# A change to a kernel

A Trainium2 kernel in raw Bass. Each change is traced through the code before it is run; then its result is given, and at the end why.

## The inputs

From the reference program:

~~~python
D_MODEL = 1024
BATCH = 1
SEQ = 256
DEPTH = 2
N_MIXERS = 2
N_ATTN_LAYERS = (DEPTH + 1) // 2
N_HGRN_LAYERS = DEPTH // 2
DILATED_GROUPS = ((128, 1), (512, 4), (2048, 16))
N_GROUPS = len(DILATED_GROUPS)
ATTN_HEADS = 8
ATTN_HEAD_DIM = D_MODEL // ATTN_HEADS
ATTN_WIDTH = ATTN_HEADS * ATTN_HEAD_DIM
NUM_BUCKETS = 32
MAX_DISTANCE = 2048
HGRN_HEADS = 8
HGRN_KDIM = 128
HGRN_VDIM = D_MODEL // HGRN_HEADS
HGRN_FWD = HGRN_HEADS * HGRN_KDIM
HGRN_CHUNK = 64
FFN_HIDDEN = ((8 * D_MODEL // 3 + 255) // 256) * 256
RMS_EPS = 1e-6
kernel_name = "hybrid_dilated_attn_hgrn2_swiglu_adaln"
_drawn_inputs = setup_inputs
def setup_inputs(seed: int = 0) -> dict:
    key = jax.random.key(seed)
    ks = jax.random.split(key, 20)
    f32 = jnp.float32
    def nrm(k, shape, fan_in, mult=1.0):
        return jax.random.normal(k, shape, f32) * (mult * fan_in ** -0.5)
    def gain(k, shape):
        return 1.0 + 0.05 * jax.random.normal(k, shape, f32)
    return {
        "x": jax.random.normal(ks[0], (BATCH, SEQ, D_MODEL), f32),
        "c": jax.random.normal(ks[1], (BATCH, D_MODEL), f32),
        "rel_bias": 0.5 * jax.random.normal(ks[2], (NUM_BUCKETS, N_GROUPS * ATTN_HEADS), f32),
        "ada_w": nrm(ks[3], (DEPTH, D_MODEL, 6 * D_MODEL), D_MODEL, 0.5),
        "ada_b": 0.02 * jax.random.normal(ks[4], (DEPTH, 6 * D_MODEL), f32),
        "norm_mix": gain(ks[5], (DEPTH, D_MODEL)),
        "norm_ffn": gain(ks[6], (DEPTH, D_MODEL)),
        "attn_w_qkv": nrm(ks[7], (N_ATTN_LAYERS, D_MODEL, N_GROUPS * 3 * ATTN_WIDTH), D_MODEL),
        "attn_w_out": nrm(ks[8], (N_ATTN_LAYERS, ATTN_WIDTH, D_MODEL), ATTN_WIDTH),
        "attn_q_gain": gain(ks[9], (N_ATTN_LAYERS, N_GROUPS, ATTN_HEAD_DIM)),
        "attn_k_gain": gain(ks[10], (N_ATTN_LAYERS, N_GROUPS, ATTN_HEAD_DIM)),
        "hgrn_w_in": nrm(ks[11], (N_HGRN_LAYERS, D_MODEL, 2 * HGRN_FWD + 2 * D_MODEL), D_MODEL),
        "hgrn_w_out": nrm(ks[12], (N_HGRN_LAYERS, D_MODEL, D_MODEL), D_MODEL),
        "hgrn_gnorm": gain(ks[13], (N_HGRN_LAYERS, HGRN_VDIM)),
        "hgrn_lower_bounds": jax.random.normal(ks[14], (DEPTH, HGRN_FWD), f32),
        "ffn_w1": nrm(ks[15], (DEPTH, D_MODEL, FFN_HIDDEN), D_MODEL),
        "ffn_w3": nrm(ks[16], (DEPTH, D_MODEL, FFN_HIDDEN), D_MODEL),
        "ffn_w2": nrm(ks[17], (DEPTH, FFN_HIDDEN, D_MODEL), FFN_HIDDEN),
    }
def setup_inputs(seed=0):
    import zlib
    import numpy as np
    out = dict(_drawn_inputs(seed))
    spreads = {}
    factors = {'norm_mix': 4.039,
     'attn_q_gain': 8.0,
     'attn_k_gain': 8.0,
     'hgrn_gnorm': 5.375,
     'hgrn_lower_bounds': 3.429,
     'norm_ffn': 3.932}
    for name, (base, spread) in spreads.items():
        noise = np.random.default_rng([zlib.crc32(name.encode()), seed]).standard_normal(out[name].shape)
        drawn = base * np.exp(spread * noise) if base else spread * noise
        out[name] = __import__('jax').numpy.asarray(drawn.astype(out[name].dtype))
    for name, factor in factors.items():
        out[name] = (out[name] * factor).astype(out[name].dtype)
    return out
~~~

## The kernel

This version passes the check below. Parts that the changes do not touch are left out, as marked.

~~~python
from contextlib import ExitStack
import numpy as np
import concourse.bass as bass
from concourse import mybir
ALU = mybir.AluOpType
ACT = mybir.ActivationFunctionType
AX_X = mybir.AxisListType.X
F32 = mybir.dt.float32
F32R = mybir.dt.float32r
I32 = mybir.dt.int32
P = 128
SEQ = 256
D = 1024
KC = D // P
T = SEQ // P
HEADS = 8
GROUPS = ((128, 1), (512, 4), (2048, 16))
NG = len(GROUPS)
BUCKETS = 32
# ... lines 20 to 29 left out
PAIRS = HEADS // 2
QU = 9
ADA_COLS = D
FIRST = 8
# ... lines 34 to 39 stand in the diff
M_FFN0 = M_OUT0 + 4
M_IN = M_FFN0 + 3 * NF
# ... lines 42 to 57 left out
    rows = np.zeros((NG, NG * HEADS), np.float32)
# ... lines 59 to 62 left out
    masks = [np.eye(P, dtype=np.int32)]
# ... lines 64 to 68 left out
    return np.concatenate(masks, axis=1)
def gh(level):
    return 1 << (level - 1)
def hybrid_trunk(nc, a, out):
    TABLE = 2 * P + P - 1
    GH = NG * HEADS
    with ExitStack() as ctx:
        def sb(name, shape, dt=F32):
            return ctx.enter_context(nc.sbuf_tensor(name, shape, dt))
        def sem(name):
            return ctx.enter_context(nc.semaphore(name))
        bank = [ctx.enter_context(nc.psum_tensor(f"bank{i}", [P, 512], F32)) for i in range(8)]
# ... lines 81 to 83 left out
        ada_w = sb("ada_w", [P, ADA_RING, ADA_COLS])
        acc = sb("acc", [P, 2, ADA_COLS])
        x = sb("x", [P, T, D])
        hT_hi = sb("hT_hi", [P, KC, SEQ], F32R)
        hT_lo = sb("hT_lo", [P, KC, SEQ], F32R)
        oT_hi = sb("oT_hi", [P, KC, SEQ], F32R)
        oT_lo = sb("oT_lo", [P, KC, SEQ], F32R)
        gate = sb("gate", [P, 2, D])
# ... lines 92 to 97 stand in the diff
        mod_b = sb("mod_b", [P, 2, 2, KC])
        lb = sb("lb", [P, 2, KC])
        lbd = sb("lbd", [P, KC])
        small = sb("small", [P, 64])
# ... lines 102 to 104 left out
        def part(at, shape):
            v = arena[:, at:at + int(np.prod(shape))]
            if len(shape) > 1:
                names = "abcd"[:len(shape)]
                v = v.rearrange(f"p ({' '.join(names)}) -> p {' '.join(names)}",
                                **{k: n for k, n in zip(names, shape)})
# ... lines 111 to 117 stand in the diff
        qkn = part(9216, [2, T * 512])
        prob = part(11264, [768])
        probT = part(12032, [768])
        bias = part(12800, [2, NG, SEQ])
        rel3 = qkn[0:NG * BUCKETS + NG, 0, 0:GH]
        tabw = qkn[0:NG * BUCKETS + NG, 0, 64:64 + TABLE]
        tabT = qkn[0:GH, 0, 512:512 + TABLE]
# ... lines 125 to 137 left out
        masks = sb("masks", [P, (LEVELS + 1) * P // 2], I32)
        def hidT(v, n):
            return v[:, 2 * (n % 2):2 * (n % 2) + 2, :]
        scratch = nc.dram_tensor("bias_rows", (GH, TABLE), F32, kind="Internal").ap()
        raw_in = [sem(f"raw_in{i}") for i in range(RAW)]
# ... lines 143 to 155 stand in the diff
            yres_t y_first newton
            r_nat r_tr r_tev r_fg r_k r_ln r_G r_D r_E r_q r_mm r_A r_zero r_X r_o r_oev r_osq r_ored r_oln r_orstd
# ... lines 158 to 160 left out
        def cols_of(w, c0, n, k0, nk):
            return w.rearrange("(k p) n -> p k n", p=P)[:, k0:k0 + nk, c0:c0 + n]
# ... lines 163 to 168 stand in the diff
                    return [(cols_of(w, col(2, 2), 256, 0, 8), 8, 0, 256)]
# ... lines 170 to 172 left out
            if M_IN <= m < M_OUT1:
                c, j = divmod(m - M_IN, 2)
                first = [1024, 0, 2048, 1536, 512, 2560, 3072, 3584][c]
# ... lines 176 to 192 left out
        def hidden_after(r):
            kind, j = ffn_step(r)
# ... lines 195 to 199 left out
        def load_bias(sp, h):
            if h >= 2:
                sp.wait_ge(s["att_nm"], 2 * (h - 1))
            skewed = bass.AP(scratch.tensor, h * TABLE, [[1, P], [HEADS * TABLE, NG], [1, SEQ]])
# ... lines 204 to 209 stand in the diff
                sp.dma_start(rows[r0:r0 + nr, :], src).then_inc(s["rows_in"], 16)
            for g in range(NG):
                sp.wait_ge(s["pool_setup"], 4)
                sp.dma_start(rel3[g * BUCKETS:(g + 1) * BUCKETS, g * HEADS:(g + 1) * HEADS],
                             a["rel_bias"][:, g * HEADS:(g + 1) * HEADS]).then_inc(s["rel_in"], 16)
# ... lines 215 to 234 stand in the diff
            for t in range(T):
                sp.wait_ge(s["res"], 4 * 3 + 2 * (t + 1))
                sp.dma_start(out[0, t * P:(t + 1) * P, :], x[:, t]).then_inc(s["out_done"], 16)
            sp.wait_ge(s["out_done"], 16 * T)
        @block.gpsimd
        def _(pool):
            pool.memset(ident[:], 0.0).then_inc(s["pool_setup"], 1)
# ... lines 242 to 265 stand in the diff
                pool.dma_start(ada_w[:, n % ADA_RING], a["ada_w"][layer, k * P:(k + 1) * P, b * ADA_COLS:(b + 1) * ADA_COLS]
# ... lines 267 to 284 left out
            for half in range(2):
                for level in range(1, LEVELS + 1):
# ... lines 287 to 297 stand in the diff
            return J - 1 if J > LATE else J
        def probs(J):
            return (part(9216, [384]), part(9600, [384])) if second(J) else (prob, probT)
# ... lines 301 to 308 left out
        def _(pe):
# ... lines 310 to 327 left out
            def norm_t(q, t):
# ... lines 329 to 331 left out
                for g in range(2):
                    for k in range(4):
                        c = (4 * g + k) * P
                        mm = nc.tensor.transpose(bank[4 + 2 * t + g][:, k * P:(k + 1) * P], xn[:, t, c:c + P], ident[:])
                    mm.then_inc(s["xn_tr"], 1)
            def first_units(q, m, dst):
                for t in range(T):
                    for j in range(2):
                        if q and (t, j) == (0, 1):
                            norm_t(q, 1)
                        pe.wait_ge(s["xn_lo"], 4 * q + 2 * t + j + 1)
                        unit(m + j, hT_hi, hT_lo, 4, 4 * j, 512, dst, j == 0, j == 1, tiles=(t,))
# ... lines 344 to 352 stand in the diff
                src = acc[:, blk % 2, :]
                if kind == "row":
                    mm = nc.tensor.matmul(bank[b][:], ones[:], src[:, half:half + 512], start=True, stop=True)
                else:
                    for j in range(kind):
# ... lines 358 to 393 stand in the diff
                pr, hh, qt = J // 4, J // 2 % 2, 1 - J % 2
                pe.wait_ge(s["qk_tev"], 6 * (pr + 1))
# ... lines 396 to 400 left out
                for g in range(NG):
                    dst = score_bank(J)[:, g * w:(g + 1) * w] if (g + 1) * w <= 512 else bank[5][:, 0:w]
# ... lines 403 to 414 left out
            def att_values(J):
# ... lines 416 to 427 left out
                mm.then_inc(s["att_pv"], 1)
            def qkv_extra(m):
                pr, j = divmod(m, QU)
                if pr >= 1:
# ... lines 432 to 434 left out
                    if j % 2 == 0 and j > 0:
# ... lines 436 to 447 stand in the diff
            Y = [[bank[0], bank[1]], [bank[2], bank[3]]]
            def out_tile(v, t):
                unit(M_OUT0 + v, oT_hi, oT_lo, 2, 2 * v, 512, Y, v == 0, False, tiles=(t,))
            pe.wait_ge(s["v_ev"], 2 * PAIRS)
            pe.wait_ge(s["qk_norm"], 3 * PAIRS)
# ... lines 453 to 616 left out
        def _(act):
            count = {}
            def copy(dst, src):
                return nc.scalar.activation(dst, src, ACT.Copy)
            def round_unit(m):
                if m >= UNITS:
                    return
                act.wait_ge(raw_in[m % RAW], need[m])
                if m >= SPL:
                    act.wait_ge(s["pe_unit"], m - SPL + 1)
                copy(whi[:, m % SPL, :], raw[:, m % RAW, :]).then_inc(s["rounded"], 1)
            def ada_row(r):
                blk, _, half = TASKS[r]
                layer, what = divmod(blk, ADA_BLOCKS)
                act.wait_ge(s["ada_red"], r + 1)
                dst = late_gate if (layer, what) == (1, 5) else gate[:, what // 5, :]
                copy(dst[:, half:half + 512], bank[7][:]).then_inc(s["ada_ev"], 1)
            def rsqrt(dst, src, ln_sem, out_sem, n, scale):
                nc.scalar.activation(dst, src, ACT.Ln, bias=eps[:, 0:1], scale=scale).then_inc(s[ln_sem], 1)
                act.wait_ge(s[ln_sem], n + 1)
                nc.scalar.activation(dst, dst, ACT.Exp, scale=-0.5).then_inc(s[out_sem], 1)
            def norm_stats(q, t):
                if q:
# ... lines 640 to 646 stand in the diff
                nc.scalar.activation(junk, x[:, t], ACT.Square, accum_out=small[:, t:t + 1]
                                     ).then_inc(s["xn_ssq"], 1)
                act.wait_ge(s["xn_ssq"], 2 * q + t + 1)
                rsqrt(small[:, 2 + t:3 + t], small[:, t:t + 1], "xn_ln", "xn_rstd", 2 * q + t, 1.0 / D)
            def norm_round(q, t):
# ... lines 652 to 687 stand in the diff
            def qk_rsqrt(n):
                act.wait_ge(s["qk_red"], n + 1)
                if n:
                    act.wait_ge(s["qk_norm"], n)
                rsqrt(small[:, 16:24], small[:, 8:16], "qk_ln", "qk_rstd", n, 1.0 / P)
            def qk_evac(n, which):
                pr, g = divmod(n, 3)
                act.wait_ge(s["qk_tr"], 2 * n + which + 1)
# ... lines 696 to 702 stand in the diff
                                     ).then_inc(s["qk_tev"], 1)
            def v_evac(pr, c):
                n = 5 * pr + 3 + c
# ... lines 706 to 712 stand in the diff
                i.then_inc(s["v_ev"], 1)
            def att_exp(J):
# ... lines 715 to 717 left out
                nc.scalar.activation(pr_, pr_, ACT.Exp, bias=stat(J, 2), accum_out=stat(J, 3)).then_inc(s["att_p"], 1)
# ... lines 719 to 728 left out
            def att_out(J):
                h, qt = J // 2, 1 - J % 2
                act.wait_ge(s["att_pv"], J + 1)
# ... lines 732 to 741 stand in the diff
                        att_out(J - 1)
                    if j % 2 == 0 and j < 8:
# ... lines 744 to 757 stand in the diff
            att_exp(LATE)
# ... lines 759 to 816 left out
            def rec_out(half):
# ... lines 818 to 822 left out
                for t in range(T):
                    copy(rV[:, t, half * 512:(half + 1) * 512], bank[6 + t][:]).then_inc(s["r_oev"], 1)
# ... lines 825 to 828 left out
            def rec_out_round(half, t):
                act.wait_ge(s["r_otr"], 2 * half + t + 1)
                nc.scalar.activation(oT_hi[:, 4 * half:4 * half + 4, t * P:(t + 1) * P],
                                     bank[6 + t][:].rearrange("p (h t) -> p h t", t=P), ACT.Copy,
                                     scale=cols[:, GNORM0:GNORM0 + 1]).then_inc(s["r_ohi"], 1)
            def rec_transposed(n):
# ... lines 835 to 840 stand in the diff
                i.then_inc(s["r_tev"], 1)
# ... lines 842 to 899 left out
        def _(dve):
            def fp(v):
                return v.bitcast(F32)
            def split_unit(m):
                if m >= UNITS:
                    return
                dve.wait_ge(s["rounded"], m + 1)
                nc.vector.tensor_tensor(wlo[:, m % SPL, :], raw[:, m % RAW, :], fp(whi[:, m % SPL, :]), ALU.subtract
                                        ).then_inc(s["split"], 1)
            def ada_op(n):
                blk, k = divmod(n, KC)
                if n < 2 * KC:
                    w = first_w[n % FIRST]
                    dve.wait_ge(first_in[n % FIRST], 16 * (n // FIRST + 1))
                else:
                    w = ada_w[:, n % ADA_RING]
# ... lines 916 to 931 stand in the diff
            def ada_evac(r, b=7):
                blk, kind, half = TASKS[r]
# ... lines 934 to 943 stand in the diff
                    dst = late_gate if (layer, what) == (1, 5) else gate[:, what // 5, :]
                    i = nc.vector.tensor_copy(dst[:, half:half + 512], bank[b][:])
# ... lines 946 to 949 left out
                i.then_inc(s["ada_ev"], 1)
            def scale_gain(layer, sub, src, c=0, n=KC):
                first = NORM0 + (2 * sub + layer) * KC + c
                g = cols[:, first:first + n]
                return nc.vector.scalar_tensor_tensor(out=mod_a[:, layer, sub, c:c + n], in0=src, scalar=1.0, in1=g,
                                                      op0=ALU.add, op1=ALU.mult)
            done = [0]
            def refine(y, ss, n, c, inv):
                v, w = small[:, c:c + n], small[:, c + n:c + 2 * n]
                nc.vector.tensor_scalar(v, ss, -0.5 * inv, -0.5 * EPS, ALU.mult, ALU.add)
                nc.vector.tensor_tensor(w, y, y, ALU.mult).then_inc(s["newton"], 1)
                dve.wait_ge(s["newton"], done[0] + 1)
                nc.vector.tensor_tensor(w, w, v, ALU.mult).then_inc(s["newton"], 1)
                dve.wait_ge(s["newton"], done[0] + 2)
                nc.vector.scalar_tensor_tensor(out=y, in0=w, scalar=1.5, in1=y, op0=ALU.add, op1=ALU.mult
                                               ).then_inc(s["newton"], 1)
                dve.wait_ge(s["newton"], done[0] + 3)
                done[0] += 3
            def norm_scale(q, t):
                dve.wait_ge(s["xn_rstd"], 2 * q + t + 1)
                refine(small[:, 2 + t:3 + t], small[:, t:t + 1], 1, 4 + 2 * t, 1.0 / D)
                nc.vector.tensor_scalar(xn[:, t], x[:, t], small[:, 2 + t:3 + t], None, ALU.mult
                                        ).then_inc(s["xn_s"], 1)
            def norm_affine(q, t):
                layer, sub = q // 2, q % 2
                dve.wait_ge(s["xn_tr"], 4 * q + 2 * t + 1)
                for kc in range(4):
                    i = nc.vector.tensor_scalar(hT[:, kc, t * P:(t + 1) * P], bank[4 + 2 * t][:, kc * P:(kc + 1) * P],
                                                mod_a[:, layer, sub, kc:kc + 1], mod_b[:, layer, sub, kc:kc + 1],
                                                ALU.mult, ALU.add)
                i.then_inc(s["xn_aff"], 1)
            def norm_rest(q, t):
                for g in range(2):
                    dve.wait_ge(s["xn_hi"], 4 * q + 2 * t + g + 1)
                    v = lambda y: y[:, 4 * g:4 * g + 4, t * P:(t + 1) * P]
                    nc.vector.tensor_tensor(v(hT_lo), v(hT), fp(v(hT_hi)), ALU.subtract).then_inc(s["xn_lo"], 1)
# ... lines 986 to 997 left out
            def residual(q, last_unit, blocks):
                g = gate[:, 0, :] if q % 2 == 0 else (gate[:, 1, :] if q == 1 else late_gate)
                for b in blocks:
# ... lines 1001 to 1005 left out
                    cut = slice(c * 512, (c + 1) * 512)
                    n = 4 * q + b
                    if n >= 2:
                        dve.wait_ge(s["res"], n - 1)
# ... lines 1010 to 1045 stand in the diff
                    dve.wait_ge(s["qk_rstd"], n)
                nc.vector.tensor_reduce(small[:, 8:16], sq[:, :, :].rearrange("p t (h d) -> p (t h) d", d=P), AX_X,
                                        ALU.add).then_inc(s["qk_red"], 1)
            def qk_normalise(n):
                dve.wait_ge(s["qk_rstd"], n + 1)
                if n >= 2:
                    dve.wait_ge(s["qk_tr"], 2 * (n - 1))
# ... lines 1053 to 1059 stand in the diff
                                                bank[b + t][:].rearrange("p (h d) -> p h d", d=P), r, ALU.mult)
                i.then_inc(s["qk_norm"], 1)
# ... lines 1062 to 1093 left out
            def att_out(J):
                h, qt = J // 2, 1 - J % 2
                dve.wait_ge(s["ot_hi"], J + 1)
                cut = slice(qt * P, (qt + 1) * P)
                nc.vector.tensor_tensor(oT_lo[:, h, cut], out_bank(J)[:, ::-1], fp(oT_hi[:, h, cut]), ALU.subtract
                                        ).then_inc(s["ot_ev"], 1)
            def qkv_extra(m):
                pr, j = divmod(m, QU)
                J = 4 * (pr - 1) + j // 2
                if pr >= 1 and j % 2 == 0 and j > 0:
# ... lines 1104 to 1118 stand in the diff
                    ada_evac(r)
            split_unit(M_OUT0 + AHEAD)
# ... lines 1121 to 1138 left out
            def ffn(f, base):
                q = 2 * f + 1
                boundary(q, base - 1)
                for r in range(3 * NF):
# ... lines 1143 to 1155 left out
                    if jt is not None:
                        n = NF * f + jt
                        dve.wait_ge(s["f_hi"], n + 1)
                        nc.vector.tensor_tensor(hidT(oT_lo, n), bank[6][:].rearrange("p (k t) -> p k t", k=2),
                                                fp(hidT(oT_hi, n)), ALU.subtract).then_inc(s["f_lo"], 1)
# ... lines 1161 to 1168 left out
            nc.vector.memset(Am, 0.0).then_inc(s["r_zero"], 1)
# ... lines 1170 to 1175 stand in the diff
                    cut = slice(h * SEQ, (h + 1) * SEQ)
                    i = nc.vector.tensor_scalar(forget[:, cut], rk[half][:, cut], lb[:, 1, c:c + 1],
# ... lines 1178 to 1180 left out
                nc.vector.tensor_scalar(rk[half], forget, -1.0, 1.0, ALU.mult, ALU.add).then_inc(s["r_k"], 1)
# ... lines 1182 to 1279 left out
                rec_out_rest(1, t)
# ... lines 1281 to 1302 stand in the diff
    return [(half, 2 * (step - first) + i) for i in range(2)] if first <= step < first + 5 else []
# ... lines 1304 to 1324 left out
~~~

## The check

Each version is built for the chip and then run in the instruction-level simulator with its race detector on. The run must end, and the outputs must be finite and agree with the reference within bounds. A version can fail by a data race, a semaphore race, a deadlock, NaN or inf, wrong values, a read of memory that it has not written, or a refusal by the build. The simulator fills memory that was never written with NaN and refuses most reads of bytes that still belong to an earlier tile.

## Change 1, to the kernel above

~~~diff
--- before.py
+++ after.py
@@ -34,6 +34,7 @@
 ADA_RING = 2
 ADA_BLOCKS = 6 * D // ADA_COLS
 ADA_LATE = 2 * KC + PAIRS * QU + 4
+ORDER0 = (0, 2, 4, 1, 3, 5, 6, 7, 8)
 LEVELS = 8
 PRODUCTS = LEVELS + 2
 M_OUT0 = PAIRS * QU
@@ -92,6 +93,7 @@
         ident = sb("ident", [P, P])
         ones = sb("ones", [P, P])
         rows = sb("rows", [64, P])
+        crow = sb("crow", [KC, P])
         cols = sb("cols", [P, 64])
         cact = sb("cact", [P, KC])
         mod_a = sb("mod_a", [P, 2, 2, KC])
@@ -111,7 +113,7 @@
             return v
         hT = part(0, [KC, SEQ])
         xn = part(3072, [T, D])
-        first_w = [part(at, [ADA_COLS]) for at in (0, 1024, 2048, 5120, 6144, 7168, 8192, 11264)]
+        first_w = [part(at, [ADA_COLS]) for at in (2048, 5120, 6144, 7168, 8192, 11264, 12288, 13312)]
         qT = part(0, [2, NG, 2 * SEQ])
         kT = part(3072, [2, NG, 2 * SEQ])
         vN = part(6144, [2, T, NG * 2 * P])
@@ -143,13 +145,13 @@
         ada_in = [sem(f"ada_in{i}") for i in range(ADA_RING)]
         first_in = [sem(f"first_in{i}") for i in range(FIRST)]
         bias_in = [sem(f"bias_in{i}") for i in range(2)]
-        names = """x_in rows_in masks_in rel_in tab_out out_done
+        names = """x_in c_in rows_in masks_in rel_in tab_out out_done
             rounded split pe_unit
             pool_setup
-            cols_t cols_s cact_s lbd_s lb_s
-            ada_used ada_half ada_red ada_ev adab_in0 adab_in1 ada_zero
+            c_t cols_t cols_s cact_s lbd_s lb_s
+            ada_used ada_red ada_ev adab_in0 adab_in1 ada_zero
             tab_mm tab_cp
-            xn_ssq xn_ln xn_rstd xn_s xn_tr xn_aff xn_aff_s xn_hi xn_lo res
+            h0_raw h0_aff h0_aff_s xn_ssq xn_ln xn_rstd xn_s xn_tr xn_aff xn_aff_s xn_hi xn_lo res
             qk_sq qk_red qk_ln qk_rstd qk_norm qk_tr qk_tev v_ev
             att_s att_m att_nm att_p att_rs att_pn att_tr pt_ev att_pv ot_hi ot_ev
             f_sil f_hid f_tr f_hi f_lo
@@ -163,6 +165,7 @@
         def pieces(m):
             if m < M_OUT0:
                 pr, j = divmod(m, QU)
+                j = ORDER0[j] if pr == 0 else j
                 w = a["attn_w_qkv"][0]
                 col = lambda g, which: (3 * g + which) * D + pr * 256
                 if j == 8:
@@ -204,6 +207,7 @@
             sp.dma_start(bias[:, h % 2], skewed).then_inc(bias_in[h % 2], 16)
         @block.sync
         def _(sp):
+            sp.dma_start(crow[:], a["c"].rearrange("a (k d) -> (a k) d", d=P)).then_inc(s["c_in"], 16)
             sp.dma_start(x[:], a["x"][0].rearrange("(t p) d -> p t d", p=P)).then_inc(s["x_in"], 16)
             for n, (name, r0, nr) in enumerate(ROWS):
                 src = a[name].rearrange(ROW_AP[name], d=P)
@@ -215,20 +219,23 @@
             sp.dma_start(rel3[NG * BUCKETS:, :], a["mask_rows"]).then_inc(s["rel_in"], 16)
             sp.dma_start(tabw, a["distance_table"]).then_inc(s["rel_in"], 16)
             for m in range(UNITS):
-                if m == 0:
-                    sp.wait_ge(s["ada_used"], KC)
+                if m < 2:
+                    sp.wait_ge(s["ada_used"], (5, KC)[m])
                 if m >= RAW:
                     sp.wait_ge(s["split"], m - RAW + 1)
                 for src, nk, c0, n in pieces(m):
                     slot = raw[:, m % RAW, :].rearrange("p (k n) -> p k n", k=nk)
                     sp.dma_start(slot[:, :, c0:c0 + n], src).then_inc(raw_in[m % RAW], 16)
                 if m == 2:
-                    sp.dma_start(masks[:], a["pair_masks"]).then_inc(s["masks_in"], 16)
                     sp.wait_ge(s["tab_cp"], 1)
                     sp.dma_start(scratch, tabT).then_inc(s["tab_out"], 16)
+                if m == 6:
                     sp.wait_ge(s["tab_out"], 16)
+                    sp.wait_ge(s["ada_used"], 2 * KC)
                     load_bias(sp, 0)
                     load_bias(sp, 1)
+                if m == 20:
+                    sp.dma_start(masks[:], a["pair_masks"]).then_inc(s["masks_in"], 16)
                 for h in range(2, HEADS):
                     if m == QU * (h // 2 + 1) + 4 * (h % 2):
                         load_bias(sp, h)
@@ -242,24 +249,33 @@
             pool.memset(ones[:], 1.0).then_inc(s["pool_setup"], 1)
             pool.memset(eps[:], EPS).then_inc(s["pool_setup"], 1)
             pool.memset(rel3, 0.0).then_inc(s["pool_setup"], 1)
-            pool.wait_ge(s["pool_setup"], 1)
-            pool.affine_select(out=ident[:], in_=ident[:], compare_op=ALU.not_equal, fill=1.0, base=0,
-                               pattern=[[-1, P]], channel_multiplier=1).then_inc(s["pool_setup"], 1)
+            def ada_bias(layer, b):
+                blk = ADA_BLOCKS * layer + b
+                pool.wait_ge(s["ada_zero"], blk + 1)
+                src, dst = a["ada_b"][layer:layer + 1, b * ADA_COLS:(b + 1) * ADA_COLS], acc[0:1, blk % 2, :]
+                if blk < 2:
+                    src = halves(a["ada_b"][0:1, :], blk)
+                    dst = dst.rearrange("p (w c) -> p w c", w=2)
+                pool.dma_start(dst, src).then_inc(s[f"adab_in{blk % 2}"], 16)
             for n in range(2 * ADA_BLOCKS * KC):
                 layer, b, k = n // (ADA_BLOCKS * KC), n // KC % ADA_BLOCKS, n % KC
-                if k == 0:
-                    blk = ADA_BLOCKS * layer + b
-                    if blk >= 2:
-                        pool.wait_ge(s["ada_red"], tasks_until(blk - 2))
-                        pool.memset(acc[:, blk % 2], 0.0).then_inc(s["ada_zero"], 1)
-                    pool.wait_ge(s["ada_zero"], max(1, blk))
-                    pool.dma_start(acc[0:1, blk % 2, :], a["ada_b"][layer:layer + 1, b * ADA_COLS:(b + 1) * ADA_COLS]
-                                   ).then_inc(s[f"adab_in{blk % 2}"], 16)
+                blk = ADA_BLOCKS * layer + b
+                if k == 0 and blk >= 2:
+                    pool.wait_ge(s["ada_red"], tasks_until(blk - 2))
+                    pool.memset(acc[:, blk % 2], 0.0).then_inc(s["ada_zero"], 1)
+                if k == 0 and blk:
+                    ada_bias(layer, b)
                 if n < 2 * KC:
                     if n >= FIRST:
-                        pool.wait_ge(s["ada_used"], n - FIRST + 1)
-                    pool.dma_start(first_w[n % FIRST], a["ada_w"][layer, k * P:(k + 1) * P, b * ADA_COLS:(b + 1) * ADA_COLS]
-                                   ).then_inc(first_in[n % FIRST], 16)
+                        pool.wait_ge(s["ada_used"], KC if n == FIRST else n - FIRST + 1)
+                    pool.dma_start(first_w[n % FIRST].rearrange("p (w c) -> p w c", w=2),
+                                   halves(a["ada_w"][0, k * P:(k + 1) * P, :], blk)).then_inc(first_in[n % FIRST], 16)
+                    if n == 1:
+                        pool.wait_ge(s["pool_setup"], 1)
+                        pool.affine_select(out=ident[:], in_=ident[:], compare_op=ALU.not_equal, fill=1.0, base=0,
+                                           pattern=[[-1, P]], channel_multiplier=1).then_inc(s["pool_setup"], 1)
+                    if n == 2:
+                        ada_bias(0, 0)
                     continue
                 if n >= 2 * KC + ADA_RING:
                     pool.wait_ge(s["ada_used"], n - ADA_RING + 1)
@@ -287,11 +303,28 @@
                     rec_diff(half, level)
         PURE = PAIRS * QU
         def chunk_end(n):
+            if n < 3:
+                return 4 + n
             pr, c = divmod(n, 5)
             return pr * QU + (2 * c + 2 if c < 4 else 9)
+        def chunk_bank(n):
+            return 4 if n == 2 else 2 * (n % 2)
         def blocks_of(qt):
             return [(g, kt) for g in range(NG) for kt in range(qt + 1)]
         LATE = 4 * (PAIRS - 1)
+        def qk_bank(n, which):
+            return bank[7] if n < 3 and which else bank[6]
+        def qk_sets(m):
+            pr, j = divmod(m, QU)
+            if pr == 0:
+                return [(j - 5, which) for which in range(2)] if 5 <= j <= 7 else []
+            return [(3 * pr + (j - 3) // 2, (j - 3) % 2)] if pr < PAIRS and 3 <= j <= 8 else []
+        def qk_last(m):
+            pr, j = divmod(m, QU)
+            first = 3 if pr == 0 else 1
+            step = 1 if pr == 0 else 2
+            n, odd = divmod(j - first, step)
+            return 3 * pr + n if pr < PAIRS and odd == 0 and 0 <= n < 3 else None
         def second(J):
             return J > LATE and J % 2 == 1
         def before(J):
@@ -344,9 +377,9 @@
             pv = [0, 0]
             def reduce_task(r, b=7):
                 blk, kind, half = TASKS[r]
-                pe.wait_ge(s["ada_half" if r == 1 else "ada_used"], KC * (blk + 1))
-                if r:
-                    pe.wait_ge(s["ada_ev"], 1 if r == 2 else r)
+                pe.wait_ge(s["ada_used"], KC * (blk + 1))
+                if r > 1:
+                    pe.wait_ge(s["ada_ev"], r)
                 if pv[0]:
                     pe.wait_ge(s["ot_ev"], pv[0])
                 pv[1] = r + 1
@@ -358,36 +391,59 @@
                         mm = nc.tensor.matmul(bank[b][:, j:j + 1], src[:, half + j * P:half + (j + 1) * P],
                                               ones[:, 0:1], start=True, stop=True)
                 mm.then_inc(s["ada_red"], 1)
+            pe.wait_ge(s["c_in"], 16)
+            pe.wait_ge(s["pool_setup"], 5)
+            nc.tensor.transpose(bank[0][:, 0:KC], crow[:], ident[0:KC, 0:KC]).then_inc(s["c_t"], 1)
             pe.wait_ge(s["rows_in"], 16 * len(ROWS))
-            pe.wait_ge(s["pool_setup"], 5)
-            nc.tensor.transpose(bank[0][:, 0:NROWS], rows[0:NROWS, :], ident[0:NROWS, 0:NROWS]).then_inc(s["cols_t"], 1)
+            nc.tensor.transpose(bank[1][:, 0:NROWS], rows[0:NROWS, :], ident[0:NROWS, 0:NROWS]).then_inc(s["cols_t"], 1)
             pe.wait_ge(s["rel_in"], 16 * 5)
-            nc.tensor.matmul(bank[1][0:GH, 0:TABLE], rel3, tabw, start=True, stop=True).then_inc(s["tab_mm"], 1)
+            nc.tensor.matmul(bank[2][0:GH, 0:TABLE], rel3, tabw, start=True, stop=True).then_inc(s["tab_mm"], 1)
             for t in range(T):
                 norm_t(0, t)
-            for r in range(3):
-                reduce_task(r, 3 if r < 2 else 2)
+            reduce_task(0, 3)
+            def half_unit(m, half, tiles):
+                n = m % 3
+                b = chunk_bank(n)
+                for t in tiles:
+                    pe.wait_ge(s["xn_lo"], 2 * half + t + 1)
+                    unit(m, hT_hi, hT_lo, 4, 4 * half, 512, [[bank[b]], [bank[b + 1]]], half == 0, half == 1, tiles=(t,))
+            pe.wait_ge(s["cact_s"], 1)
+            pe.wait_ge(s["cols_s"], 1)
+            half_unit(0, 0, (0, 1))
             pe.wait_ge(s["tab_cp"], 1)
+            half_unit(1, 0, (0, 1))
+            pe.wait_ge(s["h0_raw"], 4)
+            half_unit(2, 0, (0,))
+            reduce_task(1)
+            half_unit(2, 0, (1,))
             def qkv_unit(m):
+                if m < 6:
+                    half_unit(m, 1, (0, 1))
+                    return
                 pr, j = divmod(m, QU)
                 n = 5 * pr + min(j // 2, 4)
-                if j % 2 == 0 and n >= 2:
+                if j % 2 == 0:
                     c = (n - 2) % 5
                     if c < 3:
                         pe.wait_ge(s["qk_norm"], 3 * ((n - 2) // 5) + c + 1)
                     else:
                         pe.wait_ge(s["v_ev"], 2 * ((n - 2) // 5) + c - 2)
-                b = 2 * (n % 2)
+                b = chunk_bank(n)
                 nk, w = (8, 256) if j == 8 else (4, 512)
                 unit(m, hT_hi, hT_lo, nk, 0 if j == 8 else 4 * (j % 2), w, [[bank[b]], [bank[b + 1]]],
                      j % 2 == 0, j % 2 == 1 or j == 8)
             def qk_transposes(n, which):
                 pe.wait_ge(s["qk_norm"], n + 1)
-                pe.wait_ge(s["qk_tev"], 2 * n + which)
+                if n >= 3:
+                    pe.wait_ge(s["qk_tev"], 2 * n + which)
+                elif n:
+                    pe.wait_ge(s["qk_tev"], 2 * n + which - 1)
+                elif which:
+                    pe.wait_ge(s["ada_ev"], 2)
                 for h in range(2):
                     for t in range(T):
                         c = t * 512 + (2 * which + h) * P
-                        mm = nc.tensor.transpose(bank[6][:, h * SEQ + t * P:h * SEQ + (t + 1) * P],
+                        mm = nc.tensor.transpose(qk_bank(n, which)[:, h * SEQ + t * P:h * SEQ + (t + 1) * P],
                                                  qkn[:, n % 2, c:c + P], ident[:])
                 mm.then_inc(s["qk_tr"], 1)
             def att_scores(J):
@@ -436,12 +492,10 @@
                         att_values(J - 1)
                     if j % 2 == 1:
                         att_transposes(J)
-                if pr < PAIRS and 3 <= j <= 8:
-                    qk_transposes(3 * pr + (j - 3) // 2, (j - 3) % 2)
-            first_units(0, 0, [[bank[0]], [bank[1]]])
-            for m in range(PURE):
-                if m >= 2:
-                    qkv_unit(m)
+                for n, which in qk_sets(m):
+                    qk_transposes(n, which)
+            for m in range(3, PURE):
+                qkv_unit(m)
                 qkv_extra(m)
                 for r in tasks_at(m):
                     reduce_task(r)
@@ -640,7 +694,7 @@
                     act.wait_ge(s["res"], 4 * (q - 1) + 2 * (t + 1))
                 else:
                     act.wait_ge(s["x_in"], 16)
-                    act.wait_ge(s["pool_setup"], 3)
+                    act.wait_ge(s["pool_setup"], 4)
                 if q or t:
                     act.wait_ge(s["xn_ssq"], 2 * q + t)
                 junk = part(2048, [D]) if q else sq[:, :, :].rearrange("p a b -> p (a b)")
@@ -652,36 +706,55 @@
                 layer, sub = q // 2, q % 2
                 cut = slice(t * P, (t + 1) * P)
                 act.wait_ge(s["xn_tr"], 4 * q + 2 * t + 2)
-                if q == 0:
-                    act.wait_ge(s["xn_aff"], t + 1)
-                    copy(hT_hi[:, 0:4, cut], hT[:, 0:4, cut]).then_inc(s["xn_hi"], 1)
-                    act.wait_ge(s["ada_ev"], 3)
                 for kc in range(4, KC):
                     i = nc.scalar.activation(hT[:, kc, cut], bank[5 + 2 * t][:, (kc - 4) * P:(kc - 3) * P],
                                              ACT.Identity, bias=mod_b[:, layer, sub, kc:kc + 1],
                                              scale=mod_a[:, layer, sub, kc:kc + 1])
                 i.then_inc(s["xn_aff_s"], 1)
-                if q:
-                    act.wait_ge(s["xn_aff"], 2 * q + t + 1)
-                    copy(hT_hi[:, 0:4, cut], hT[:, 0:4, cut]).then_inc(s["xn_hi"], 1)
-                act.wait_ge(s["xn_aff_s"], 2 * q + t + 1)
+                act.wait_ge(s["xn_aff"], 2 * q + t - 1)
+                copy(hT_hi[:, 0:4, cut], hT[:, 0:4, cut]).then_inc(s["xn_hi"], 1)
+                act.wait_ge(s["xn_aff_s"], 2 * q + t - 1)
                 copy(hT_hi[:, 4:8, cut], hT[:, 4:8, cut]).then_inc(s["xn_hi"], 1)
-            act.wait_ge(s["cols_s"], 1)
-            nc.scalar.activation(cact[:], cols[:, 0:KC], ACT.Silu).then_inc(s["cact_s"], 1)
-            act.wait_ge(s["lbd_s"], 1)
-            nc.scalar.activation(lb[:, 0, :], lbd[:], ACT.Sigmoid).then_inc(s["lb_s"], 1)
+            act.wait_ge(s["c_t"], 1)
+            nc.scalar.activation(cact[:], bank[0][:, 0:KC], ACT.Silu).then_inc(s["cact_s"], 1)
             nc.scalar.preload_act_table_set("natural_log_exp_and_others")
             for t in range(T):
                 norm_stats(0, t)
+            act.wait_ge(s["tab_mm"], 1)
+            copy(tabT, bank[2][0:GH, 0:TABLE]).then_inc(s["tab_cp"], 1)
+            act.wait_ge(s["newton"], 3)
+            for t in range(T):
+                nc.scalar.activation(xn[:, t], x[:, t], ACT.Copy, scale=small[:, 2 + t:3 + t]).then_inc(s["xn_s"], 1)
+            for t in range(T):
+                for g in range(2):
+                    act.wait_ge(s["xn_tr"], 2 * t + g + 1)
+                    copy(hT[:, 4 * g:4 * g + 4, t * P:(t + 1) * P],
+                         bank[4 + 2 * t + g][:].rearrange("p (k t) -> p k t", k=4)).then_inc(s["h0_raw"], 1)
+            def first_round(half, t):
+                cut = slice(t * P, (t + 1) * P)
+                first = 4 * half + 2
+                for kc in range(first, 4 * half + 4):
+                    i = nc.scalar.activation(hT[:, kc, cut], hT[:, kc, cut], ACT.Identity, bias=mod_b[:, 0, 0, kc:kc + 1],
+                                             scale=mod_a[:, 0, 0, kc:kc + 1])
+                i.then_inc(s["h0_aff_s"], 1)
+                act.wait_ge(s["h0_aff_s"], 2 * half + t + 1)
+                act.wait_ge(s["h0_aff"], 2 * half + t + 1)
+                copy(hT_hi[:, 4 * half:4 * half + 4, cut], hT[:, 4 * half:4 * half + 4, cut]).then_inc(s["xn_hi"], 1)
             round_unit(0)
-            norm_round(0, 0)
+            act.wait_ge(s["h0_raw"], 4)
+            act.wait_ge(s["ada_ev"], 1)
+            first_round(0, 0)
+            first_round(0, 1)
             round_unit(1)
-            norm_round(0, 1)
+            round_unit(2)
+            act.wait_ge(s["ada_ev"], 2)
+            first_round(1, 0)
+            first_round(1, 1)
             def qk_square(n):
                 act.wait_ge(s["pe_unit"], chunk_end(5 * (n // 3) + n % 3))
                 if n:
                     act.wait_ge(s["qk_red"], n)
-                b = 2 * ((5 * (n // 3) + n % 3) % 2)
+                b = chunk_bank(5 * (n // 3) + n % 3)
                 for t in range(T):
                     i = nc.scalar.activation(sq[:, t], bank[b + t][:], ACT.Square)
                 i.then_inc(s["qk_sq"], 1)
@@ -696,7 +769,7 @@
                 if pr >= 2:
                     act.wait_ge(s["att_s"], 4 * (pr - 1))
                 view = lambda y: y.rearrange("p (b t) -> p b t", t=P)
-                dst, src = view((qT, kT)[which][:, pr % 2, g, :]), view(bank[6][:])
+                dst, src = view((qT, kT)[which][:, pr % 2, g, :]), view(qk_bank(n, which)[:])
                 if which == 0:
                     src = src[:, :, ::-1]
                 nc.scalar.activation(dst, src, ACT.Copy, scale=gains[:, which * NG + g:which * NG + g + 1]
@@ -706,7 +779,7 @@
                 act.wait_ge(s["pe_unit"], chunk_end(n))
                 if pr >= 2:
                     act.wait_ge(s["att_pv"], 4 * (pr - 1))
-                b = 2 * (n % 2)
+                b = chunk_bank(n)
                 for t in range(T):
                     i = copy(vN[:, pr % 2, t, 512:768], bank[b + t][:, 0:256]) if c else \
                         copy(vN[:, pr % 2, t, 0:512], bank[b + t][:])
@@ -732,10 +805,10 @@
                 copy(oT_hi[:, h, qt * P:(qt + 1) * P], out_bank(J)[:, ::-1]).then_inc(s["ot_hi"], 1)
             def qkv_extra(m):
                 pr, j = divmod(m, QU)
-                if pr < PAIRS and j in (1, 3, 5):
-                    qk_square(3 * pr + j // 2)
-                if pr < PAIRS and j in (2, 4, 6):
-                    qk_rsqrt(3 * pr + j // 2 - 1)
+                if qk_last(m - 1) is not None:
+                    qk_rsqrt(qk_last(m - 1))
+                if qk_last(m) is not None:
+                    qk_square(qk_last(m))
                 if pr >= 1:
                     J = 4 * (pr - 1) + j // 2
                     if j % 2 == 0 and j > 0:
@@ -744,14 +817,13 @@
                         att_exp(J)
                     if j % 2 == 1:
                         att_evac(J)
-                if pr < PAIRS:
-                    if 3 <= j <= 8:
-                        qk_evac(3 * pr + (j - 3) // 2, (j - 3) % 2)
-                    if j >= 7:
-                        v_evac(pr, j - 7)
+                for n, which in qk_sets(m):
+                    qk_evac(n, which)
+                if pr < PAIRS and j >= 7:
+                    v_evac(pr, j - 7)
             gains = cols[:, GAIN0:GAIN0 + 2 * NG]
             act.wait_ge(s["cols_s"], 2)
-            for m in range(PURE):
+            for m in range(1, PURE):
                 round_unit(m + AHEAD)
                 qkv_extra(m)
             round_unit(M_OUT0 + AHEAD)
@@ -835,6 +907,9 @@
                 half = n // 2
                 act.wait_ge(s["r_tr"], n + 1)
                 dst = rq[half] if n % 2 else rk[half]
+                if n == 0:
+                    act.wait_ge(s["lbd_s"], 1)
+                    nc.scalar.activation(lb[:, 0, :], lbd[:], ACT.Sigmoid).then_inc(s["lb_s"], 1)
                 for g in range(2):
                     i = nc.scalar.activation(dst[:, g * 512:(g + 1) * 512], bank[6 + g][:],
                                              ACT.Silu if n % 2 else ACT.Sigmoid)
@@ -916,16 +991,8 @@
                     dve.wait_ge(ada_in[n % ADA_RING], 16 * ((n - 2 * KC) // ADA_RING + 1))
                 if k == 0:
                     dve.wait_ge(s[f"adab_in{blk % 2}"], 16 * (blk // 2 + 1))
-                if n < 2 * KC:
-                    for half, signal in enumerate(("ada_half", "ada_used")):
-                        if n:
-                            dve.wait_ge(s[signal], n)
-                        cut = slice(half * 512, (half + 1) * 512)
-                        nc.vector.scalar_tensor_tensor(out=acc[:, blk % 2, cut], in0=w[:, cut],
-                                                       scalar=cact[:, k:k + 1], in1=acc[:, blk % 2, cut],
-                                                       op0=ALU.mult, op1=ALU.add).then_inc(s[signal], 1)
-                    return
-                dve.wait_ge(s["ada_used"], n)
+                if n:
+                    dve.wait_ge(s["ada_used"], n)
                 nc.vector.scalar_tensor_tensor(out=acc[:, blk % 2], in0=w, scalar=cact[:, k:k + 1],
                                                in1=acc[:, blk % 2], op0=ALU.mult, op1=ALU.add
                                                ).then_inc(s["ada_used"], 1)
@@ -934,10 +1001,9 @@
                 layer = blk // ADA_BLOCKS
                 dve.wait_ge(s["ada_red"], r + 1)
                 src = bank[b][:, 0:KC]
-                if blk == 1:
-                    c = half // P
-                    i = scale_gain(layer, 0, bank[b][:, 0:kind], c, kind)
-                    i.then_inc(s["ada_ev"], 1)
+                if blk < 2:
+                    nc.vector.tensor_copy(mod_b[:, 0, 0, 4 * blk:4 * blk + 4], bank[b][:, 0:4])
+                    scale_gain(0, 0, bank[b][:, 4:8], 4 * blk, 4).then_inc(s["ada_ev"], 1)
                     return
                 what = blk % ADA_BLOCKS
                 if what in (2, 5):
@@ -1010,36 +1076,53 @@
                     nc.vector.tensor_tensor(sq[:, b % 2], bank[b][:], g[:, cut], ALU.mult).then_inc(s["yres_t"], 1)
                     dve.wait_ge(s["yres_t"], n + 1)
                     nc.vector.tensor_tensor(x[:, t, cut], x[:, t, cut], sq[:, b % 2], ALU.add).then_inc(s["res"], 1)
-            nc.vector.memset(acc[:], 0.0).then_inc(s["ada_zero"], 1)
-            dve.wait_ge(s["cols_t"], 1)
-            nc.vector.tensor_copy(cols[:, 0:NROWS], bank[0][:, 0:NROWS]).then_inc(s["cols_s"], 1)
-            dve.wait_ge(s["cols_s"], 1)
-            nc.vector.tensor_scalar(cols[:, GAIN0:GAIN0 + NG], cols[:, GAIN0:GAIN0 + NG], float(P) ** -0.5, None,
-                                    ALU.mult).then_inc(s["cols_s"], 1)
-            nc.vector.tensor_tensor(lbd[:], cols[:, LB0 + KC:LB0 + 2 * KC], cols[:, LB0:LB0 + KC], ALU.subtract
-                                    ).then_inc(s["lbd_s"], 1)
-            dve.wait_ge(s["lb_s"], 1)
-            nc.vector.tensor_scalar(lb[:, 1, :], lb[:, 0, :], -1.0, 1.0, ALU.mult, ALU.add).then_inc(s["lbd_s"], 1)
+            def first_affine(half, t):
+                cut = slice(t * P, (t + 1) * P)
+                for kc in range(4 * half, 4 * half + 2):
+                    i = nc.vector.tensor_scalar(hT[:, kc, cut], hT[:, kc, cut], mod_a[:, 0, 0, kc:kc + 1],
+                                                mod_b[:, 0, 0, kc:kc + 1], ALU.mult, ALU.add)
+                i.then_inc(s["h0_aff"], 1)
+            def first_rest(half, t):
+                dve.wait_ge(s["xn_hi"], 2 * half + t + 1)
+                v = lambda y: y[:, 4 * half:4 * half + 4, t * P:(t + 1) * P]
+                nc.vector.tensor_tensor(v(hT_lo), v(hT), fp(v(hT_hi)), ALU.subtract).then_inc(s["xn_lo"], 1)
+            for blk in range(2):
+                nc.vector.memset(acc[:, blk], 0.0).then_inc(s["ada_zero"], 1)
             dve.wait_ge(s["cact_s"], 1)
-            dve.wait_ge(s["ada_zero"], 1)
-            for n in range(2 * KC):
+            for n in range(KC):
                 ada_op(n)
                 if n == 1:
-                    dve.wait_ge(s["tab_mm"], 1)
-                    nc.vector.tensor_copy(tabT, bank[1][0:GH, 0:TABLE]).then_inc(s["tab_cp"], 1)
-                if n in (4, 5):
-                    norm_scale(0, n - 4)
-                if n == 12:
-                    ada_evac(0, 3)
+                    dve.wait_ge(s["cols_t"], 1)
+                    nc.vector.tensor_copy(cols[:, NORM0:NORM0 + NROWS], bank[1][:, 0:NROWS]).then_inc(s["cols_s"], 1)
+                    dve.wait_ge(s["cols_s"], 1)
+                    nc.vector.tensor_scalar(cols[:, GAIN0:GAIN0 + NG], cols[:, GAIN0:GAIN0 + NG], float(P) ** -0.5,
+                                            None, ALU.mult).then_inc(s["cols_s"], 1)
+                    nc.vector.tensor_tensor(lbd[:], cols[:, LB0 + KC:LB0 + 2 * KC], cols[:, LB0:LB0 + KC],
+                                            ALU.subtract).then_inc(s["lbd_s"], 1)
+                if n == 3:
+                    dve.wait_ge(s["xn_rstd"], 2)
+                    refine(small[:, 2:4], small[:, 0:2], 2, 4, 1.0 / D)
             split_unit(0)
-            ada_evac(1, 3)
+            ada_evac(0, 3)
+            dve.wait_ge(s["ada_ev"], 1)
+            dve.wait_ge(s["h0_raw"], 4)
+            first_affine(0, 0)
+            first_affine(0, 1)
+            first_rest(0, 0)
+            first_rest(0, 1)
+            ada_op(KC)
+            split_unit(1)
+            for n in range(KC + 1, KC + 4):
+                ada_op(n)
+            split_unit(2)
+            for n in range(KC + 4, 2 * KC):
+                ada_op(n)
+            ada_evac(1)
             dve.wait_ge(s["ada_ev"], 2)
-            norm_affine(0, 0)
-            ada_evac(2, 2)
-            norm_rest(0, 0)
-            norm_affine(0, 1)
-            split_unit(1)
-            norm_rest(0, 1)
+            first_affine(1, 0)
+            first_affine(1, 1)
+            first_rest(1, 0)
+            first_rest(1, 1)
             def qk_reduce(n):
                 dve.wait_ge(s["qk_sq"], n + 1)
                 if n:
@@ -1053,7 +1136,7 @@
                 if n == 0:
                     dve.wait_ge(s["tab_out"], 16)
                 refine(small[:, 16:24], small[:, 8:16], 8, 32, 1.0 / P)
-                b = 2 * ((5 * (n // 3) + n % 3) % 2)
+                b = chunk_bank(5 * (n // 3) + n % 3)
                 for t in range(T):
                     r = small[:, 16 + 4 * t:20 + 4 * t].rearrange("p (h o) -> p h o", o=1).to_broadcast([P, 4, P])
                     i = nc.vector.tensor_tensor(qkn[:, n % 2, t * 512:(t + 1) * 512].rearrange("p (h d) -> p h d", d=P),
@@ -1104,15 +1187,15 @@
                     att_out(J - 1)
                 if pr >= 1 and j % 2 == 0 and j < 8:
                     att_max(J)
-                ada_op(2 * KC + m)
+                for n in range(ada_done(m - 1), ada_done(m)):
+                    ada_op(2 * KC + n)
                 if pr >= 1 and j % 2 == 0 and j < 8:
                     att_normalise(J)
-                if pr < PAIRS:
-                    if j in (1, 3, 5):
-                        qk_reduce(3 * pr + j // 2)
-                    if j in (2, 4, 6):
-                        qk_normalise(3 * pr + j // 2 - 1)
-            for m in range(PURE):
+                if qk_last(m - 1) is not None:
+                    qk_normalise(qk_last(m - 1))
+                if qk_last(m) is not None:
+                    qk_reduce(qk_last(m))
+            for m in range(1, PURE):
                 split_unit(m + AHEAD)
                 qkv_extra(m)
                 for r in tasks_at(m):
@@ -1170,6 +1253,10 @@
             dve.wait_ge(s["r_zero"], 1)
             def rec_gates(half):
                 dve.wait_ge(s["r_tev"], 2 * half + 1)
+                if half == 0:
+                    dve.wait_ge(s["lb_s"], 1)
+                    nc.vector.tensor_scalar(lb[:, 1, :], lb[:, 0, :], -1.0, 1.0, ALU.mult, ALU.add
+                                            ).then_inc(s["lbd_s"], 1)
                 dve.wait_ge(s["lbd_s"], 2)
                 for h in range(4):
                     c = 4 * half + h
@@ -1281,22 +1368,25 @@
             split_unit(M_OUT1 + 2 + AHEAD)
             ffn(1, M_FFN1)
             residual(3, UNITS - 1, range(4))
-ROWS = [("c", 0, 8), ("norm_mix", 8, 16), ("norm_ffn", 24, 16), ("attn_q_gain", 40, 3), ("attn_k_gain", 43, 3),
-        ("hgrn_lower_bounds", 46, 16), ("hgrn_gnorm", 62, 1)]
-ROW_AP = {"c": "a (k d) -> (a k) d", "norm_mix": "a (k d) -> (a k) d", "norm_ffn": "a (k d) -> (a k) d",
+ROWS = [("norm_mix", 0, 16), ("norm_ffn", 16, 16), ("attn_q_gain", 32, 3), ("attn_k_gain", 35, 3),
+        ("hgrn_lower_bounds", 38, 16), ("hgrn_gnorm", 54, 1)]
+ROW_AP = {"norm_mix": "a (k d) -> (a k) d", "norm_ffn": "a (k d) -> (a k) d",
           "attn_q_gain": "a g d -> (a g) d", "attn_k_gain": "a g d -> (a g) d",
           "hgrn_lower_bounds": "a (k d) -> (a k) d", "hgrn_gnorm": "a d -> a d"}
-NROWS = 63
+NROWS = 55
 NORM0, GAIN0, LB0, GNORM0 = 8, 40, 46, 62
+def halves(v, blk):
+    return v.rearrange("p (w h c) -> p w h c", w=ADA_BLOCKS, h=2)[:, 0:2, blk, :]
 TASKS = [(blk, kind, c0) for blk in range(2 * ADA_BLOCKS)
-         for kind, c0 in ([("row", 0), ("row", 512)] if blk % ADA_BLOCKS in (2, 5) else
-                          [(KC // 2, 0), (KC // 2, 512)] if blk == 1 else [(KC, 0)])]
+         for kind, c0 in ([("row", 0), ("row", 512)] if blk % ADA_BLOCKS in (2, 5) else [(KC, 0)])]
 def tasks_until(block):
     return sum(1 for t in TASKS if t[0] <= block)
 def tasks_at(m):
-    late = {3: [9], 8: [10], 14: [11], 15: [12], 20: [13]}
-    return {9: [3], 10: [4], 18: [5], 26: [6]}.get(m, []) + late.get(m - M_FFN0, [])
-AT_NORM = {1: (7, 8), 2: (14, 15)}
+    late = {3: [8], 8: [9], 14: [10], 15: [11], 20: [12]}
+    return {9: [2], 10: [3], 18: [4], 26: [5]}.get(m, []) + late.get(m - M_FFN0, [])
+def ada_done(m):
+    return -(-max(0, m - 2) * PAIRS * QU // (PAIRS * QU - 3))
+AT_NORM = {1: (6, 7), 2: (13, 14)}
 TRANSPOSED = (2, 4, 8, 10)
 def products_at(step):
     half, first = (0, 5) if step < 11 else (1, 11)
~~~

### Trace

1. Hunks in order.
 - ORDER0 permutes pair 0's unit order; `crow` [8,128] is new.
 - `first_w` moves to 2048, 5120..9216 and 11264..14336.
 - Semaphores: c_in, c_t, h0_raw, h0_aff, h0_aff_s added; ada_half gone.
 - SP: c is loaded first, unit waits become 5 and 8, bias loads move to m=6, masks to m=20.
 - Pool: `ada_bias`, halved blocks 0/1, later `affine_select`.
 - PE: `chunk_bank`, `qk_bank`, `qk_sets`, `half_unit`, `reduce_task`, transposes over banks 0, 1 and 4-7.
 - ACT: cact from bank 0, tabT copy, xn scaling, raw hT copies, `first_round`, norm_round counts minus 2, lb sigmoid later.
 - DVE: single ada_op, evac of blocks 0/1, `first_affine`, `first_rest`, `ada_done` pacing, lb row later.
 - ROWS drop c (55 rows); TASKS lose one entry, and tasks_at and AT_NORM shift.

2. Are the halved blocks right? `halves` views 6144 columns as w=6, h=2, c=512 and takes w=0,1 at h=blk: shift half, then scale half. Source and destination are [128,2,512]. Task blk sums 8 columns: 0-3 go to mod_b[4blk:4blk+4], 4-7 through scale_gain at c=4blk. Gains start at NORM0=8; `cols[:, 8:63]` takes 55 rows: norm_mix 8, norm_ffn 24, gains 40 and 43, lb 46, gnorm 62. The constants agree.

3. acc initialisation. DVE memsets raise ada_zero to 1 and 2; `ada_bias` waits blk+1. Block 2: Pool waits ada_red 1, memsets (3), waits 3. DVE sees adab_in before its first accumulate. Values 16*(blk//2+1) still fit.

4. first_w bytes. hT is 0..2048, xn 3072..5120, qkn 9216..11264, with rel3/tabw/tabT in 9216..10111. None of the eight slots meets them. Slot 7 ends at 14336, where bias ends, so it stays inside the arena. Slots 6 and 7 lie over bias; n=14 and 15 are their last readers, and SP waits `ada_used` 2*KC before load_bias. Slots 1-4 lie under kT slot 1 and vN; v_evac waits pe_unit 8, which needs xn_lo 4, issued on DVE after op 15. Reload n=8 waits ada_used 8, which covers every reused slot. Closed.

5. Start-up banks.
 - Bank 0 holds c, bank 1 rows, bank 2 the table, bank 3 task 0, banks 4-7 the xn transposes.
 - Unit 0 writes 0/1 after cact_s and cols_s.
 - Unit 1 writes 2/3 after tab_cp; bank 3's reader is ada_evac(0,3), and xn_lo 1 (waited by unit 0) follows it on DVE after `ada_ev` 1.
 - Unit 2 writes 4/5 after h0_raw 4.
 - Task 1 writes bank 7, whose raw copy is the fourth h0_raw.
 Each bank has one open accumulation group, so no start clears another's bits.

6. Could the start deadlock? DVE ops 0-7 need cact (c_t, Pool's 5th setup), cols_t and xn_rstd 2; none needs a unit. Pool issues affine_select after only two loads. ACT needs tab_mm and newton 3 (done at n=3), then xn_tr 4 from PE. SP sends unit 0 at ada_used 5, unit 1 at 8. ACT rounds 0; DVE splits it, evacuates task 0 (ada_red 1), runs first_affine; ACT's first_round makes xn_hi. DVE later splits 1 and 2 before evacuating task 1, and PE needs split 2 before reduce_task(1). Even with only two split slots, round_unit(2) needs pe_unit 1, which unit 0 gives. SP at m=2 sends its raw data before waiting tab_cp. No cycle.

7. hT ordering. ACT scales kc 2,3 and DVE 0,1 in half 0; 6,7 and 4,5 in half 1. Both wait h0_raw 4 and ada_ev 1 or 2. ACT waits h0_aff and h0_aff_s 2*half+t+1 before copying to hT_hi; first_rest waits xn_hi. DVE's own write-then-read is carried by h0_aff to xn_hi, needed since the Trainium skill says the pipeline flush does not secure a same-engine read. Totals: xn_tr, xn_hi and xn_lo reach 4, xn_s 2. xn_aff and xn_aff_s stay 0, so q=1, t=0 waits 1 as printed.

8. Unit order. ORDER0 gives slots 0-5 the j values 0,2,4,1,3,5: first halves of chunks 0,1,2, then second halves. half_unit uses m%3 and half m//3. chunk_end gives 4,5,6. Unit 6 uses banks 2/3 after qk_norm 2; unit 8 banks 0/1 after qk_norm 3; m=9 banks 2/3 after v_ev 1. These match the evicted chunks.

9. qk steps. qk_last: m=3,4,5 in pair 0, j=1,3,5 later, None at m>=36. ACT m=4: rsqrt(0), square(1) with qk_red 1. DVE m=4: normalise(0), reduce(1). m=5: PE unit 5, then transposes(0,0) in bank 6 and (0,1) in bank 7 after ada_ev 2. m=6: waits qk_tev 1 and 2, the previous reader of each bank; m=7: 3 and 4; n=3: 6, then 7. normalise(2) reuses qkn slot 0 after qk_tr 2. PE at m=6 wants qk_norm 2, produced by DVE step 5, which needs units through 5 only. Closed.

10. Bank 7 at m=9: does reduce_task(2) overwrite k of chunk 2 before ACT reads it? Its waits are ada_used 24 and `ada_ev` 2; neither is a wait on qk_tev itself. But qkv_unit(9) first waits v_ev 1, and ACT's step 7 issues qk_evac(2,1) before v_evac(0,0). ScalarE is a strict FIFO in the Trainium skill's PSUM page, but issue order alone is not completion. Is there a firmer line? PE's qkv_extra(9) has j=0 and precedes the task; att_scores opens with `pe.wait_ge(s["qk_tev"], 6 * (pr + 1))`, 6 for J=0, though its call at j=0 is in left-out lines. The AT j%2==0 pattern on ACT (`att_exp(J)`) suggests it. Either route orders the read; low residual.

11. Ada pacing. ada_done: 0 to m=2, 2 at m=3, 8 at m=9, 18 at m=18, 27 at m=26, 36 at m=35. Tasks need 8, 16, 24 at those steps: met. Block 4 starts at m=17, after task 3 (m=10); block 5 at m=25, after task 4 (m=18); block 6 at m=32, after task 5 (m=26). All task numbers shift by one consistently. Where the final task (15, formerly 16) is issued is left out.

12. The rest. refine on two columns uses small 4:8, free. lb: ACT sigmoid after lbd_s 1, DVE waits lb_s, then lbd_s 2 before use. bias_rows: tabT is read by scratch DMA, and normalise(0) waits tab_out. masks at m=20 precede their use in the recurrence, whose wait is unseen. crow adds 512 bytes; the total cannot be formed. New operands are legal: PSUM is read by ACT and DVE only, with fp32 writes.

13. Weighing: no fault is found in the printed lines. The riskiest access is bank 7's double use as transpose target and task bank, closed by `ada_ev` 2 before it and by v_ev 1 after qk_evac(2,1). Residual risk lies in unseen lines, mainly a hard-coded last task and arena size. The forecast is a pass.

Verdict before the run: it passes the check (chance of passing: 82 in 100).

### Result

The version passed the check. It also gave the right result on a Trainium2 chip.

## Why change 1 passed

A near version failed with a data race:

~~~text
PsumBankConflict: PSUM bank conflict (core 0): DVE READ(bank4) and the earlier Activation READ(bank4) both use PSUM bank 4, partitions 0-31, and nothing orders them: the earlier instruction is Activation instruction #15 and engine DVE is only synchronized with Activation instructions through #13.
Prior Instruction I-5188 : ACT Activation out=[dt.float32@arena_set+768:[[14336, 128], [1, 128]]] in=[dt.float32@bank4_set+384:[[512, 128], [1, 128]], dt.float32@mod_b_set+3:[[32, 128], [1, 1]], dt.float32@mod_a_set+3:[[32, 128], [1, 1]], 0] func=ActivationFunctionType.Identity  update:S[h0_aff_s]++1
[cut]
~~~

From that version to this one (the hunks that bear on the fault; 3 others are left out):

~~~diff
--- before.py
+++ after.py
@@ -728,20 +727,20 @@
                 nc.scalar.activation(xn[:, t], x[:, t], ACT.Copy, scale=small[:, 2 + t:3 + t]).then_inc(s["xn_s"], 1)
             for t in range(T):
-                act.wait_ge(s["xn_tr"], 2 * t + 2)
-                copy(hT[:, 4:8, t * P:(t + 1) * P], bank[5 + 2 * t][:].rearrange("p (k t) -> p k t", k=4)
-                     ).then_inc(s["h0_raw"], 1)
+                for g in range(2):
+                    act.wait_ge(s["xn_tr"], 2 * t + g + 1)
+                    copy(hT[:, 4 * g:4 * g + 4, t * P:(t + 1) * P],
+                         bank[4 + 2 * t + g][:].rearrange("p (k t) -> p k t", k=4)).then_inc(s["h0_raw"], 1)
             def first_round(half, t):
                 cut = slice(t * P, (t + 1) * P)
-                first = 4 * half + (2 if t == 0 or half else 0)
+                first = 4 * half + 2
                 for kc in range(first, 4 * half + 4):
-                    src = hT[:, kc, cut] if half else bank[4 + 2 * t][:, kc * P:(kc + 1) * P]
-                    i = nc.scalar.activation(hT[:, kc, cut], src, ACT.Identity, bias=mod_b[:, 0, 0, kc:kc + 1],
+                    i = nc.scalar.activation(hT[:, kc, cut], hT[:, kc, cut], ACT.Identity, bias=mod_b[:, 0, 0, kc:kc + 1],
                                              scale=mod_a[:, 0, 0, kc:kc + 1])
                 i.then_inc(s["h0_aff_s"], 1)
                 act.wait_ge(s["h0_aff_s"], 2 * half + t + 1)
-                if half or t == 0:
-                    act.wait_ge(s["h0_aff"], (0, 1, 2)[half + t] + 1 if half else 1)
+                act.wait_ge(s["h0_aff"], 2 * half + t + 1)
                 copy(hT_hi[:, 4 * half:4 * half + 4, cut], hT[:, 4 * half:4 * half + 4, cut]).then_inc(s["xn_hi"], 1)
             round_unit(0)
+            act.wait_ge(s["h0_raw"], 4)
             act.wait_ge(s["ada_ev"], 1)
             first_round(0, 0)
@@ -1082,6 +1080,5 @@
                 cut = slice(t * P, (t + 1) * P)
                 for kc in range(4 * half, 4 * half + 2):
-                    src = hT[:, kc, cut] if half else bank[4 + 2 * t][:, kc * P:(kc + 1) * P]
-                    i = nc.vector.tensor_scalar(hT[:, kc, cut], src, mod_a[:, 0, 0, kc:kc + 1],
+                    i = nc.vector.tensor_scalar(hT[:, kc, cut], hT[:, kc, cut], mod_a[:, 0, 0, kc:kc + 1],
                                                 mod_b[:, 0, 0, kc:kc + 1], ALU.mult, ALU.add)
                 i.then_inc(s["h0_aff"], 1)
@@ -1109,6 +1106,7 @@
             ada_evac(0, 3)
             dve.wait_ge(s["ada_ev"], 1)
-            dve.wait_ge(s["xn_tr"], 1)
+            dve.wait_ge(s["h0_raw"], 4)
             first_affine(0, 0)
+            first_affine(0, 1)
             first_rest(0, 0)
             first_rest(0, 1)
~~~

The place that could most easily break is the first normalisation, where ScalarE and VectorE each scale part of the same hT half. In the near version both took half 0 of tile t = 0 straight from `bank[4 + 2 * t]`, bank 4: `first_round` for kc 2 and 3, `first_affine` for kc 0 and 1. For t = 1 ScalarE took all four kc. Both streams follow `ada_ev` 1 and nothing orders them against each other. The message fits: its Activation reads bank4 at +384 and writes arena +768, which is kc 3, t 0. The opposing DVE READ has no printed id; it is likely one of `first_affine(0, 0)`.

Now only ScalarE empties the transpose banks, by `copy(hT[:, 4 * g:4 * g + 4, ...], bank[4 + 2 * t + g]...)`. `dve.wait_ge(s["h0_raw"], 4)` holds VectorE until all four copies are done, and both engines then scale disjoint kc slices of hT in SBUF. PE writes bank 4 again only after `pe.wait_ge(s["h0_raw"], 4)`.

The rule stands in the message and in the Trainium skill's PSUM page: two engines must not access one bank and 32-partition quadrant at once, two reads and disjoint columns included. That page reports such read pairs raising the error on trn2; the near version on a chip is not run.

The trace in hindsight. The forecast was right. Steps 5 and 7 hold the deciding lines: `h0_raw` 4 guards PE's writes to banks 4 and 5, and both engines' work on hT. No step asked whether ScalarE and VectorE might read one bank together, the near version's fault; step 13 named bank 7 as riskiest instead.

Step 8 is false in "These match the evicted chunks": unit 8 writes banks 0/1, last held by chunk 0, which needs qk_norm 1. Its wait of 3 belongs to chunk 2 and is merely stronger.

Step 10's second route, `att_scores` at j=0, was a guess from left-out lines; its v_ev route stands in printed code. The pass settles the doubts over the arena total, the masks wait and the final task.

To carry over. When a change splits the emptying of a PSUM bank between ScalarE and VectorE, check that their reads of that bank and quadrant are ordered, even where both only read and their columns are disjoint.
